# A change to a kernel

A Trainium2 kernel in raw Bass. Each change is traced through the code before it is run; then its result is given, and at the end why.

## The inputs

From the reference program:

~~~python
D_MODEL = 1024
BATCH = 1
SEQ = 1024
DEPTH = 1
MEM_TOKENS = 256
EPS = 1e-6
GLA_HEADS = 4
GLA_DK = 64
GLA_DV = 128
GLA_GATE_RANK = 16
GLA_GATE_NORM = 16.0
GLA_CHUNK = 64
MLA_HEADS = 8
MLA_Q_RANK = 256
MLA_KV_RANK = 128
MLA_NOPE = 64
MLA_ROPE = 32
MLA_QK = MLA_NOPE + MLA_ROPE
MLA_V = 64
ROPE_THETA = 10000.0
Q_BLOCK = 128
XA_HEADS = 4
XA_HEAD_DIM = 128
D_FF = 2816
CONV_W = 3
GLA_QK_W = GLA_HEADS * GLA_DK
GLA_V_W = GLA_HEADS * GLA_DV
MLA_OUT_W = MLA_HEADS * MLA_V
MIX_WIDTH = GLA_V_W + MLA_OUT_W
IN_SPLITS = (GLA_QK_W, GLA_QK_W, GLA_V_W, GLA_GATE_RANK, GLA_V_W, MLA_Q_RANK, MLA_KV_RANK, MLA_ROPE)
IN_WIDTH = int(sum(IN_SPLITS))
IN_SPLIT_POINTS = tuple(int(p) for p in np.cumsum(IN_SPLITS)[:-1])
DEPTH_2 = 2
CHUNK = 64
QBLOCK = 128
MAX_STREAM_OFFSET = 4096
D_SSD = D_MODEL
SSD_HEADDIM = 64
SSD_HEADS = D_SSD // SSD_HEADDIM
SSD_GROUPS = 4
D_STATE = 128
SSD_CONV = 4
SSD_CHUNK = CHUNK
D_CONV = D_MODEL
CONF_KERNEL = 31
DIFF_HEADS = 8
DIFF_DK = 64
def setup_inputs(seed=0):
    out = dict(first_inputs(seed))
    for name, value in second_inputs(seed + 1).items():
        if name != "x":
            out[name + "_2"] = value
    return out
def setup_inputs(seed=0):
    import zlib
    import numpy as np
    out = dict(_drawn_inputs(seed))
    spreads = {}
    factors = {'norm_mix': 2.765,
     'gla_out_norm': 5.186,
     'mla_q_a_norm': 8.0,
     'mla_kv_a_norm': 8.0,
     'mla_q_norm': 8.0,
     'mla_k_norm': 8.0,
     'norm_xa': 8.0,
     'norm_mem': 8.0,
     'xa_q_norm': 8.0,
     'xa_k_norm': 8.0,
     'norm_ffn': 3.36,
     'ffn_conv_b': 5.027,
     'a_conv_b_2': 25.656,
     'a_d_skip_2': 165.812,
     'a_dw_b_2': 6.758,
     'a_ln_w_2': 36.339,
     'a_ln_b_2': 64.0,
     'c_q_norm_w_2': 6.177,
     'c_k_norm_w_2': 5.464,
     'c_lq1_2': 38.576,
     'c_lk1_2': 64.0,
     'c_lq2_2': 2.827,
     'c_lk2_2': 23.245,
     'c_subln_w_2': 189.902,
     'a_norm_w_2': 4.607,
     'a_dt_bias_2': 46.655,
     'a_a_log_2': 27.16,
     'a_ssd_norm_w_2': 41.311}
    for name, (base, spread) in spreads.items():
        noise = np.random.default_rng([zlib.crc32(name.encode()), seed]).standard_normal(out[name].shape)
        drawn = base * np.exp(spread * noise) if base else spread * noise
        out[name] = __import__('jax').numpy.asarray(drawn.astype(out[name].dtype))
    for name, factor in factors.items():
        out[name] = (out[name] * factor).astype(out[name].dtype)
    return out
~~~

## The kernel

This version passes the check below. Parts that the changes do not touch are left out, as marked.

~~~python
from contextlib import ExitStack
import numpy as np
import concourse.bass as bass
from concourse import mybir
ALU = mybir.AluOpType
ACT = mybir.ActivationFunctionType
AX = mybir.AxisListType.X
F32 = mybir.dt.float32
F32R = mybir.dt.float32r
I32 = mybir.dt.int32
U32 = mybir.dt.uint32
P = 128
# ... lines 13 to 38 left out
STREAM = {}
# ... lines 40 to 47 left out
N_STREAM = _at
# ... lines 49 to 68 left out
    def __call__(self, ins, wait=True):
# ... lines 70 to 76 left out
        self.before, self.per, self.base = self.n, per, trip * per
# ... lines 78 to 104 left out
def stream_splits(k, pool, first, last):
    three_d = lambda ap: ap.rearrange("p (q c) -> p q c", c=P)
    one = k.ones.unsqueeze(1).broadcast_to([P, KD, P])
    if first == 0:
        pool.wait_ge(k.const_loaded, 64)
    def split(n, slot, turn):
        pool.wait_ge(k.w_loaded[slot], turn * 16 + 16)
        if not isinstance(n, int) or n >= 2:
            pool.wait_ge(k.lin_done, n - 1)
        pool.tensor_tensor(three_d(k.w_hi[slot][:]), three_d(k.w_raw[slot][:]), one, ALU.mult).then_inc(k.w_split, 1)
        pool.wait_ge(k.w_split, n * 2 + 1)
        pool.tensor_tensor(k.w_lo[slot][:], k.w_raw[slot][:], k.w_hi[slot][:].bitcast(F32),
                           ALU.subtract).then_inc(k.w_split, 1)
    over_tiles(pool, first, last, split)
# ... lines 119 to 176 left out
        for j in range(1, KD) if self.early is None else ():
            dve.wait_ge(self.squared, KD * self.u + j + 1)
            if j > 1:
                dve.wait_ge(self.summed, (KD - 1) * self.u + j - 1)
            dve.tensor_tensor(acc, sq[0] if j == 1 else acc, sq[j % 2], ALU.add).then_inc(self.summed, 1)
        dve.wait_ge(self.root, 2 * self.u + 2)
        for j in range(KD + 1):
            if j < KD:
                if j >= 2:
                    dve.wait_ge(self.lo, KD * self.u + j - 1)
                dve.scalar_tensor_tensor(full[j % 2], self.x[:, j, :], self.k.cols[:, self.gain + j:self.gain + j + 1],
                                         self.rstd, ALU.mult, ALU.mult).then_inc(self.full, 1)
            if j >= 1:
                dve.wait_ge(self.hi, KD * self.u + j)
                dve.tensor_tensor(self.x_lo[:, j - 1, :], full[(j - 1) % 2], self.x_hi[:, j - 1, :].bitcast(F32),
                                  ALU.subtract).then_inc(self.lo, 1)
    def on_tensor(self, pe):
        if self.early is None:
            pe.wait_ge(self.summed, (KD - 1) * (self.u + 1))
            total = self.scratch[2]
        else:
            pe.wait_ge(self.early.summed, KD - 1)
            total = self.early.acc
        for c in range(0, self.width, HALF):
            w = min(HALF, self.width - c)
            mm = pe.matmul(self.k.aux[:, c:c + w], self.k.ones, total[:, c:c + w], start=True, stop=True)
        mm.then_inc(self.total, 1)
def block_projections(k):
    a, b = STREAM["w_in"]
    x_hi, x_lo, projA, projG = k.x_hi, k.x_lo, k.projA, k.projG
    scratch = [projG[:, j, :] for j in (8, 9, 10, 6, 7)]
    norm = Norm(k, k.h, COLS["norm_mix"], x_hi, x_lo, scratch, projG[:, 11, :], loaded=k.x_loaded)
    tables_ready = k.sem("tables_ready")
    table_steps = k.sem("table_steps")
    angles = k.sem("angles")
    with k.nc.Block() as block:
        @block.sync
        def _(sp):
            for dst, src in ((k.cols, k.dram["cols"]), (k.rows, k.dram["rows"]), (k.mats, k.dram["mats"]),
                             (k.pos, k.dram["pos"])):
                sp.dma_start(dst[:], src).then_inc(k.const_loaded, 16)
            sp.dma_start(k.h[:, 0, :], k.dram["x"][:, 0, :]).then_inc(k.x_loaded[0], 16)
            stream_loads(k, sp, 0, 1)
            for j in range(1, KD):
                sp.dma_start(k.h[:, j, :], k.dram["x"][:, j, :]).then_inc(k.x_loaded[j], 16)
# ... lines 222 to 228 stand in the diff
            norm.on_tensor(pe)
            def tile(n, slot, turn):
                linear_tile(k, pe, n, slot, turn, x_hi, x_lo, KD, ready=norm.ready if isinstance(n, int) and n == 0 else None)
            over_tiles(pe, a, b, tile)
        @block.scalar
        def _(act):
            act.wait_ge(k.const_loaded, 64)
            act.wait_ge(k.eps_set, 2)
            norm.on_scalar(act)
            act.wait_ge(angles, 4)
            for n, t in enumerate(k.rope):
                act.activation(t[:], t[:], ACT.Sin).then_inc(tables_ready, 1)
            def silu_gate(n, slot, turn):
                act.wait_ge(k.lin_done, n + 1)
                settle(k, act)
                act.activation(projG[:, n - 4, :], k.acc[:, slot, :], ACT.Silu).then_inc(k.acc_free[slot], 1)
            over_tiles(act, 12, 16, silu_gate)
        @block.vector
        def _(dve):
            dve.memset(k.eps[:, 0:1], EPS).then_inc(k.eps_set, 1)
            dve.memset(k.eps[:, 1:2], LN_EPS).then_inc(k.eps_set, 1)
            dve.wait_ge(k.const_loaded, 64)
            for j in range(KD):
                dve.wait_ge(k.x_loaded[j], 16)
            norm.on_vector(dve)
            step = Steps(dve, table_steps)
            step(dve.tensor_copy(k.posf[:], k.pos[:]))
            for which, (row, half) in enumerate((("inv1", MLA_ROPE // 2), ("inv2", ROT // 2))):
                inv = k.rows[:, ROWS[row]:ROWS[row] + half]
                ang, n = (projG[:, 8 + s, 0:TT * half].rearrange("p (t c) -> p t c", t=TT) for s in (0, 1))
                step(dve.tensor_tensor(ang, inv.unsqueeze(1).broadcast_to([P, TT, half]),
                                       k.posf[:, which * TT:(which + 1) * TT].unsqueeze(2).broadcast_to([P, TT, half]), ALU.mult))
                for quarter in (0, 1):
                    out = k.rope[2 * which + quarter]
                    magic = 12582912.0
                    step(dve.tensor_scalar(n, ang, 1.0 / (2 * np.pi), 0.25 * quarter, ALU.mult, ALU.add))
                    step(dve.tensor_scalar(n, n, magic, magic, ALU.add, ALU.subtract))
                    src = ang
                    for part in (TURN_1, TURN_2, TURN_3):
                        step(dve.scalar_tensor_tensor(out[:], n, -part, src, ALU.mult, ALU.add))
                        src = out[:]
                    step(dve.tensor_scalar(out[:], out[:], 0.5 * np.pi * quarter, 3.1415925, ALU.add, ALU.min))
                    dve.tensor_scalar(out[:], out[:], -3.1415925, None, ALU.max).then_inc(angles, 1)
                    dve.wait_ge(angles, 2 * which + quarter + 1)
            def evacuate(n, slot, turn):
                dve.wait_ge(k.lin_done, n + 1)
                settle(k, dve)
                dst = projA[:, n, :] if isinstance(n, int) and n < 4 else projG[:, n - 4, :]
                dve.tensor_copy(dst, k.acc[:, slot, :]).then_inc(k.acc_free[slot], 1)
            for n in range(4):
                evacuate(n, n % 2, n // 2)
            over_tiles(dve, 4, 12, evacuate)
class Split:
    def __init__(self, k, name, src, x_hi, x_lo, kt, loaded=None):
        self.src, self.x_hi, self.x_lo, self.kt, self.loaded = src, x_hi, x_lo, kt, loaded
        self.hi, self.lo = k.own(f"{name}_hi"), k.own(f"{name}_lo")
        self.ready = (self.lo, 0)
    def on_scalar(self, act):
        if self.loaded is not None:
            act.wait_ge(self.loaded, 16)
        for q in range(self.kt):
            act.activation(self.x_hi[:, q, :], self.src[:, q, :], ACT.Copy).then_inc(self.hi, 1)
    def on_vector(self, dve):
        for q in range(self.kt):
            dve.wait_ge(self.hi, q + 1)
            dve.tensor_tensor(self.x_lo[:, q, :], self.src[:, q, :], self.x_hi[:, q, :].bitcast(F32),
                              ALU.subtract).then_inc(self.lo, 1)
def block_residual(k, name, x_hi, x_lo, kt, split=None, reload=None, store=None, squares=None):
    a, b = STREAM[name]
    reloaded, stored, summed = k.residual_sems
    done, k.residuals = k.residuals * KD, k.residuals + 1
    with k.nc.Block() as block:
        @block.sync
        def _(sp):
            if reload is not None:
                sp.dma_start(reload[0][:], reload[1]).then_inc(reloaded, 16)
            stream_loads(k, sp, a + 2, min(b + 2, N_STREAM))
            if reload is not None:
                sp.wait_ge(reloaded, 16)
            if store is not None:
                for j in range(KD):
                    sp.wait_ge(summed, done + j + 1)
                    sp.dma_start(store[:, j, :], k.h[:, j, :]).then_inc(stored, 16)
# ... lines 312 to 318 stand in the diff
                linear_tile(k, pe, n, slot, turn, x_hi, x_lo, kt,
                            ready=split.ready if split is not None and isinstance(n, int) and n == a else None)
            tile(a, a % 2, a // 2)
            over_tiles(pe, a + 1, b, tile)
        @block.scalar
        def _(act):
            if split is not None:
                split.on_scalar(act)
            for j in range(KD) if squares is not None else ():
                act.wait_ge(summed, done + j + 1)
                squares.square(act, j, k.h[:, j, :])
        @block.vector
        def _(dve):
            if split is not None:
                split.on_vector(dve)
            def add(n, slot, turn):
                dve.wait_ge(k.lin_done, n + 1)
                h = k.h[:, n - a, :]
                dve.tensor_tensor(h, h, k.acc[:, slot, :], ALU.add).then_inc(summed, 1)
                dve.wait_ge(summed, n - a + (done + 1))
                dve.sem_inc(k.acc_free[slot], 1)
            if squares is None:
                over_tiles(dve, a, b, add)
            else:
                for j in range(KD):
                    add(a + j, (a + j) % 2, (a + j) // 2)
                    if j:
                        squares.add(dve, j - 1)
                squares.add(dve, KD - 1)
    if split is not None:
        k.release()
def newton_rsqrt(step, r, mean, t):
    dve = step.eng
    step(dve.tensor_tensor(t, r, r, ALU.mult))
    step(dve.tensor_tensor(t, t, mean, ALU.mult))
    step(dve.tensor_scalar(t, t, -0.5, 1.5, ALU.mult, ALU.add))
    step(dve.tensor_tensor(r, r, t, ALU.mult))
def block_gla(k):
    projA, projG, mix = k.projA, k.projG, k.mix
    t1, t2, t3 = (k.at(f"gla_t{i}", 32 + 4 * i, [P, SEQ]) for i in range(3))
    states = k.at("gla_states", 44, [P, SEQ // GLA_CHUNK, GLA_DV])
    k_end = k.at("gla_k_end", 52, [P, TT, P])
    v_tok = k.at("gla_v_tok", 56, [P, TT, 2 * GLA_DV])
    att = k.at("gla_att", 128, [P, 2, 2 * P])
    o_sb = k.at("gla_o", 130, [P, 2, 2 * GLA_DV])
# ... lines 364 to 758 left out
                dve.wait_ge(s["qk_turned"], h * 2 + 2)
                dve.tensor_copy(kT[:], acc[0:MLA_QK, 1, :]).then_inc(s["kT_ready"], 1)
                for t in range(TT):
                    dve.wait_ge(s["scores"], h * TT + (t + 1))
                    if t >= 2:
                        dve.wait_ge(s["exped"], h * TT + (t - 1))
                    dve.tensor_reduce(st[:, 28 + t % 2, 0:1], acc[:, t % 2, 0:(t + 1) * P], AX, ALU.max).then_inc(s["row_max"], 1)
                    dve.wait_ge(s["row_max"], h * TT + (t + 1))
                    dve.tensor_scalar(st[:, 24 + t % 2, 0:1], st[:, 28 + t % 2, 0:1], -scale, None, ALU.mult).then_inc(s["maxed"], 1)
                    if t:
                        for i in range(FIRST_GROUP[t - 1], FIRST_GROUP[t]):
                            if i % 2 == 0:
                                copy_turned(dve, h, i)
                    if more and t >= 4 and t < 7:
                        (mean_squares, gain_and_rotate, normalise)[t - 4](h + 1)
                for i in range(FIRST_GROUP[TT - 1], NG):
                    if i % 2 == 0:
                        copy_turned(dve, h, i)
                dve.wait_ge(s["pv_done"], h * NG + NG)
                step(dve.reciprocal(st[:, 27, :], st[:, 26, :]))
                dve.tensor_tensor(o_tok[:, :, bass.ds(h * MLA_V, MLA_V)],
                                  aux[:, 3 * HALF:4 * HALF].rearrange("p (t c) -> p t c", t=TT), wide(st[:, 27, :], MLA_V),
                                  ALU.mult).then_inc(s["o_read"], 1)
            mean_squares(0)
            gain_and_rotate(0)
            normalise(0)
            PER = 23
            with dve.Fori(0, MLA_HEADS - 1) as h:
                step.enter(h, PER)
                attention(h, True)
                step.leave(MLA_HEADS - 1)
            attention(MLA_HEADS - 1, False)
            for j in range(4):
                dve.wait_ge(s["o_turned"], j + 1)
                dve.tensor_copy(mix[:, 4 + j, :], acc[:, j % 2, :]).then_inc(s["mixed"], 1)
    k.release()
def block_memory(k):
    a, b = STREAM["xa_kv"]
    mem, m_hi, m_lo = k.mem, k.mem_hi, k.mem_lo
    norm = Norm(k, mem, COLS["norm_mem"], m_hi, m_lo, [k.mem_scratch[:, i, :] for i in range(5)],
                k.mem_scratch[:, 5, :], width=MEM, loaded=[k.mem_loaded] * KD)
    kk, v = k.xk, k.xv_f
    with k.nc.Block() as block:
        @block.sync
        def _(sp):
            sp.dma_start(mem[:], k.dram["mem"]).then_inc(k.mem_loaded, 16)
# ... lines 805 to 811 stand in the diff
            def tile(n, slot, turn):
                linear_tile(k, pe, n, slot, turn, m_hi, m_lo, KD, width=MEM,
                            ready=norm.ready if isinstance(n, int) and n == a else None)
            tile(a, a % 2, a // 2)
            over_tiles(pe, a + 1, b, tile)
        @block.scalar
        def _(act):
            norm.on_scalar(act)
        @block.vector
        def _(dve):
            dve.wait_ge(k.mem_loaded, 16)
            norm.on_vector(dve)
            def evacuate(n, slot, turn):
                dve.wait_ge(k.lin_done, n + 1)
                dst = (kk if n - a < 4 else v)[:, (n - a) % 4, :]
                dve.tensor_copy(dst, k.acc[:, slot, 0:MEM]).then_inc(k.acc_free[slot], 1)
            for n in range(a, b):
                evacuate(n, n % 2, n // 2)
def block_cross(k):
    a, b = STREAM["xa_q"]
    x_hi, x_lo, kk, v_f = k.x_hi, k.x_lo, k.xk, k.xv_f
    q = k.at("xa_qs", 80, [P, XA_HEADS, SEQ])
    sc = k.at("xa_scratch", 96, [P, 6, SEQ])
    norm = Norm(k, k.h, COLS["norm_xa"], x_hi, x_lo, [sc[:, i, :] for i in range(5)], sc[:, 5, :], early=k.squares)
    pr = k.at("xa_p", 96, [P, 2, XA_HEADS * MEM])
    pT = k.at("xa_pT", 104, [P, 2, SEQ])
    v = k.at("xa_v", 112, [P, 2, XA_HEADS * P])
    sq2 = k.at("xa_sq", 116, [P, 2, SEQ])
    rs = k.at("xa_rs", 124, [P, SEQ])
    krs = k.at("xa_krs", 128, [P, SEQ])
    ksq = k.at("xa_ksq", 132, [P, SEQ])
    st = k.at("xa_st", 136, [P, 32])
    acc, aux = k.acc, k.aux
    scale = XA_HD ** -0.5
    names = ("q_squared q_total q_root q_chain v_turned v_copied k_squared k_total k_root k_normed q_normed scores maxed exped "
             "normed turned copied done split_hi split_lo").split()
    s = {n: k.own(f"x_{n}") for n in names}
    with k.nc.Block() as block:
        @block.sync
        def _(sp):
# ... lines 852 to 858 stand in the diff
            def head_sum(j):
                pe.wait_ge(s["q_squared"], j + 1)
                pe.wait_ge(norm.root, 2 * norm.u + 2)
                if j >= 2:
                    pe.wait_ge(s["q_root"], 2 * (j - 1))
                for c in (0, HALF):
                    mm = pe.matmul(aux[:, (j % 2) * SEQ + c:(j % 2) * SEQ + c + HALF], k.ones, sq2[:, j % 2, c:c + HALF], start=True, stop=True)
                mm.then_inc(s["q_total"], 1)
            for j in range(XA_HEADS):
                n = a + j
                linear_tile(k, pe, n, n % 2, n // 2, x_hi, x_lo, KD, ready=norm.ready if j == 0 else None)
                if j:
                    head_sum(j - 1)
            head_sum(XA_HEADS - 1)
            pe.wait_ge(s["k_squared"], 1)
            pe.wait_ge(s["q_root"], 2 * XA_HEADS)
            for c in (0, HALF):
                mm = pe.matmul(aux[:, c:c + HALF], k.ones, ksq[:, c:c + HALF], start=True, stop=True)
            mm.then_inc(s["k_total"], 1)
            for m in range(2):
                for h in range(XA_HEADS):
                    mm = pe.transpose(aux[:, SEQ + m * HALF + h * P:SEQ + m * HALF + (h + 1) * P], v_f[:, h, m * P:(m + 1) * P], k.ident)
            mm.then_inc(s["v_turned"], 1)
            pe.wait_ge(s["k_normed"], 1)
            pe.wait_ge(s["q_normed"], XA_HEADS)
            pe.wait_ge(s["v_copied"], 1)
            def scores(t):
                if t >= 2:
                    pe.wait_ge(s["exped"], 4 * (t - 1))
                for h in range(XA_HEADS):
                    mm = pe.matmul(acc[:, t % 2, h * MEM:(h + 1) * MEM], q[:, h, t * P:(t + 1) * P], kk[:, h, :], start=True, stop=True)
                mm.then_inc(s["scores"], 1)
            scores(0)
            for t in range(TT):
                if t + 1 < TT:
                    scores(t + 1)
                pe.wait_ge(s["normed"], t + 1)
                if t:
                    pe.wait_ge(s["copied"], t)
                for m in range(2):
                    for h in range(XA_HEADS):
                        at = m * HALF + h * P
                        mm = pe.transpose(aux[:, at:at + P], pr[:, t % 2, h * MEM + m * P:h * MEM + (m + 1) * P], k.ident)
                mm.then_inc(s["turned"], 1)
                pe.wait_ge(s["copied"], t + 1)
# ... lines 904 to 957 left out
                n = a + j
                dve.wait_ge(s["q_root"], 2 * j + 2)
                dve.scalar_tensor_tensor(q[:, j, :], k.acc[:, n % 2, :], k.cols[:, COLS["xaq_norm"]:COLS["xaq_norm"] + 1], rs[:],
                                         ALU.mult, ALU.mult).then_inc(s["q_normed"], 1)
                dve.wait_ge(s["q_normed"], j + 1)
                dve.sem_inc(k.acc_free[n % 2], 1)
            dve.wait_ge(s["k_root"], 2)
            kf = kk[:].rearrange("p h c -> p (h c)")
            dve.scalar_tensor_tensor(kf, kf, k.cols[:, COLS["xak_norm"]:COLS["xak_norm"] + 1], krs[:], ALU.mult, ALU.mult).then_inc(s["k_normed"], 1)
            def lower(t):
                dve.wait_ge(s["split_hi"], t + 1)
                cols = slice(t * P, (t + 1) * P)
                dve.tensor_tensor(x_lo[:, 0:XA_HEADS, cols], aux[:, SEQ + (t % 2) * HALF:SEQ + (t % 2 + 1) * HALF].rearrange("p (h c) -> p h c", h=XA_HEADS),
                                  x_hi[:, 0:XA_HEADS, cols].bitcast(F32), ALU.subtract).then_inc(s["split_lo"], 1)
            for t in range(TT):
                r = t % 2
                dve.wait_ge(s["scores"], t + 1)
                step(dve.tensor_reduce(st[:, 16:20], acc[:, r, :].rearrange("p (h c) -> p h c", h=XA_HEADS), AX, ALU.max))
                dve.tensor_scalar(st[:, 4 * r:4 * r + 4], st[:, 16:20], -scale, None, ALU.mult).then_inc(s["maxed"], 1)
                dve.wait_ge(s["exped"], 4 * (t + 1))
                step(dve.reciprocal(st[:, 20:24], st[:, 8 + 4 * r:12 + 4 * r]))
                pv = pr[:, r, :].rearrange("p (h c) -> p h c", h=XA_HEADS)
                dve.tensor_tensor(pv, pv, st[:, 20:24].unsqueeze(2).broadcast_to([P, XA_HEADS, MEM]), ALU.mult).then_inc(s["normed"], 1)
                dve.wait_ge(s["turned"], t + 1)
                dve.tensor_copy(pT[:, r, :], aux[:, 0:SEQ]).then_inc(s["copied"], 1)
                if t:
                    lower(t - 1)
            lower(TT - 1)
    k.release()
def block_ffn_in(k, part):
    a, b = STREAM[f"ffn_gu{part}"]
    tiles = FFN_PARTS[part]
    first_tile = sum(FFN_PARTS[:part])
    x_hi, x_lo, g_hi, g_lo = k.x_hi, k.x_lo, k.g_hi, k.g_lo
    gate = k.at(f"ffn_gate{part}", 128, [P, SEQ + 2])
    conv = k.at(f"ffn_conv{part}", 132.25, [P, SEQ])
    prod = k.at(f"ffn_prod{part}", 136.25, [P, SEQ])
    norm = None
    if part == 0:
        sc = k.at("ffn_scratch", 64, [P, 6, SEQ])
        norm = Norm(k, k.h, COLS["norm_ffn"], x_hi, x_lo, [sc[:, i, :] for i in range(5)], sc[:, 5, :], early=k.squares)
    s = k.ffn_sems
    with k.nc.Block() as block:
        @block.sync
        def _(sp):
# ... lines 1003 to 1009 stand in the diff
                norm.on_tensor(pe)
            def tile(n, slot, turn):
                linear_tile(k, pe, n, slot, turn, x_hi, x_lo, KD,
                            ready=norm.ready if norm is not None and isinstance(n, int) and n == a else None)
            tile(a, a % 2, a // 2)
            over_tiles(pe, a + 1, b, tile)
        @block.scalar
        def _(act):
            if norm is not None:
                norm.on_scalar(act)
            act.wait_ge(s["padded"], part + 1)
            with act.Fori(0, tiles) as i:
                act.wait_ge(k.lin_done, i * 2 + (a + 1))
                act.wait_ge(s["conved"], i + (first_tile + part + 1))
                act.activation(gate[:, 2:SEQ + 2], k.acc[:, a % 2, :], ACT.Copy).then_inc(k.acc_free[a % 2], 1)
                act.wait_ge(s["conved"], i + (first_tile + part + 2))
                act.activation(conv[:], conv[:], ACT.Silu).then_inc(s["silued"], 1)
                act.wait_ge(s["producted"], i + (first_tile + 1))
                settle(k, act)
                act.activation(g_hi[:, i, :], prod[:], ACT.Copy).then_inc(s["hi"], 1)
        @block.vector
        def _(dve):
            if norm is not None:
                norm.on_vector(dve)
            step = Steps(dve, s["chain"], 2 * first_tile)
            dve.memset(gate[:, 0:2], 0.0).then_inc(s["padded"], 1)
            dve.wait_ge(s["padded"], part + 1)
            dve.sem_inc(s["conved"], 1)
            with dve.Fori(0, tiles) as i:
                step.enter(i, 2)
                w = [k.cols[:, bass.ds(i * 3 + (COLS["fconv_w"] + 3 * first_tile + c), 1)] for c in range(3)]
                bias = k.cols[:, bass.ds(i + (COLS["fconv_b"] + first_tile), 1)]
                dve.wait_ge(k.acc_free[a % 2], i + (a // 2 + 1))
                step(dve.tensor_scalar(conv[:], gate[:, 0:SEQ], w[0], bias, ALU.mult, ALU.add))
                step(dve.scalar_tensor_tensor(conv[:], gate[:, 1:SEQ + 1], w[1], conv[:], ALU.mult, ALU.add))
                dve.scalar_tensor_tensor(conv[:], gate[:, 2:SEQ + 2], w[2], conv[:], ALU.mult, ALU.add).then_inc(s["conved"], 1)
                dve.wait_ge(k.lin_done, i * 2 + (a + 2))
                dve.wait_ge(s["silued"], i + (first_tile + 1))
                dve.tensor_tensor(prod[:], conv[:], k.acc[:, (a + 1) % 2, :], ALU.mult).then_inc(s["producted"], 1)
                dve.wait_ge(s["producted"], i + (first_tile + 1))
                dve.wait_ge(s["hi"], i + (first_tile + 1))
                dve.tensor_tensor(g_lo[:, i, :], prod[:], g_hi[:, i, :].bitcast(F32), ALU.subtract).then_inc(k.acc_free[(a + 1) % 2], 1)
                step.leave(tiles)
def block_conv_branch(k):
    a, b = STREAM["conf_in"]
    x_hi, x_lo, uc, z = k.x_hi, k.x_lo, k.uc, k.z
    PAD = CONF_K - 1
    sig = k.at("conf_sig", 128, [P, SEQ])
    upad = k.at("conf_upad", 132, [P, SEQ + PAD])
    sc = k.at("conf_scratch", 64, [P, 6, SEQ])
    mu = k.at("conf_mu", 128, [P, SEQ])
    rstd = k.at("conf_rstd", 132, [P, SEQ])
    sq = k.at("conf_sq", 136, [P, SEQ])
    norm = Norm(k, k.h, COLS["a_norm"], x_hi, x_lo, [sc[:, i, :] for i in range(5)], sc[:, 5, :], early=k.squares)
    s = {n: k.own(f"c_{n}") for n in
                           "padded gated taps u_read conved total mean centred squared total2 root scaled silued gated2".split()}
    s["spilled"] = k.own("c_spilled")
    acc, aux = k.acc, k.aux
    with k.nc.Block() as block:
        @block.sync
        def _(sp):
            stream_loads(k, sp, a + 2, b + 2)
            for j in range(KD):
                sp.wait_ge(s["gated2"], j + 1)
                sp.dma_start(k.spill[:, j, :], uc[:, j, :]).then_inc(s["spilled"], 16)
# ... lines 1075 to 1081 stand in the diff
            def tile(n, slot, turn):
                linear_tile(k, pe, n, slot, turn, x_hi, x_lo, KD,
                            ready=norm.ready if isinstance(n, int) and n == a else None)
            tile(a, a % 2, a // 2)
            over_tiles(pe, a + 1, b, tile)
            for j in range(KD):
                pe.wait_ge(s["conved"], j + 1)
                for c in (0, HALF):
                    mm = pe.matmul(aux[:, c:c + HALF], k.ones, uc[:, j, c:c + HALF], start=j == 0, stop=j == KD - 1)
            mm.then_inc(s["total"], 1)
            for j in range(KD):
                pe.wait_ge(s["squared"], j + 1)
                for c in (0, HALF):
                    mm = pe.matmul(aux[:, SEQ + c:SEQ + c + HALF], k.ones, sq[:, c:c + HALF], start=j == 0, stop=j == KD - 1)
                mm.then_inc(s["total2"], 1)
        @block.scalar
        def _(act):
            norm.on_scalar(act)
            def gates(j, i, u):
                n, turn = i * 6 + (a + 3 * u), i * 3
                act.wait_ge(k.lin_done, n + 2)
                act.wait_ge(s["u_read"], j + 1)
                slot = (a + 3 * u + 1) % 2
                act.activation(sig[:], acc[:, slot, :], ACT.Sigmoid).then_inc(s["gated"], 1)
                act.wait_ge(s["gated"], j + 1)
                act.sem_inc(k.acc_free[slot], 1)
                slot = (a + 3 * u + 2) % 2
                act.wait_ge(k.lin_done, n + 3)
                settle(k, act)
                act.activation(z[:, j, :], acc[:, slot, :], ACT.Silu).then_inc(k.acc_free[slot], 1)
            with act.Fori(0, KD // 2) as i:
                gates(i * 2, i, 0)
                gates(i * 2 + 1, i, 1)
            load_log_exp(act)
            act.wait_ge(s["total"], 1)
            act.activation(mu[:], aux[:, 0:SEQ], ACT.Copy, scale=1.0 / D).then_inc(s["mean"], 1)
            for j in range(KD):
                act.wait_ge(s["centred"], j + 1)
                if j:
                    act.wait_ge(s["total2"], j)
                act.activation(sq[:], uc[:, j, :], ACT.Square).then_inc(s["squared"], 1)
            act.wait_ge(s["total2"], KD)
            act.activation(rstd[:], aux[:, SEQ:2 * SEQ], ACT.Ln, scale=1.0 / D, bias=k.eps[:, 1:2]).then_inc(s["root"], 1)
            act.wait_ge(s["root"], 1)
            act.activation(rstd[:], rstd[:], ACT.Exp, scale=-0.5).then_inc(s["root"], 1)
# ... lines 1127 to 1159 left out
            dve.wait_ge(s["mean"], 1)
            for j in range(KD):
                dve.tensor_tensor(uc[:, j, :], uc[:, j, :], mu[:], ALU.subtract).then_inc(s["centred"], 1)
            dve.wait_ge(s["root"], 2)
            dve.wait_ge(s["centred"], KD)
            for j in range(KD + 1):
                if j < KD:
                    dve.tensor_tensor(uc[:, j, :], uc[:, j, :], rstd[:], ALU.mult).then_inc(s["scaled"], 1)
                if j:
                    dve.wait_ge(s["silued"], j)
                    dve.tensor_tensor(uc[:, j - 1, :], uc[:, j - 1, :], z[:, j - 1, :], ALU.mult).then_inc(s["gated2"], 1)
    k.release()
def block_ssd(k):
    a_dt, a = STREAM["dt_in"]
    b = STREAM["ssd_in"][1]
    x_hi, x_lo, y = k.x_hi, k.x_lo, k.y_a
    cv = k.at("ssd_cv", 96, [P, 4, SEQ])
    raw = k.at("ssd_raw", 112, [P, SEQ + 3])
    xtok = k.at("ssd_xtok", 116.25, [P, TT, 256])
    btok = k.at("ssd_btok", 124.25, [P, TT, P])
    d4 = k.at("ssd_d4", 128.25, [P, 4, P])
    dec = k.at("ssd_dec", 130.25, [P, 4, P])
    cbm = k.at("ssd_cbm", 132.25, [P, P])
    xdt = k.at("ssd_xdt", 132.75, [P, 4, 64])
    xde = k.at("ssd_xde", 133.75, [P, 4, 64])
    t1 = k.at("ssd_t1", 134.75, [P, 4, 64])
    ysb = k.at("ssd_ysb", 135.75, [P, 4, 64])
    state = k.at("ssd_state", 136.75, [P, 4, 64])
    tab = k.at("ssd_tab", 137.75, [P, 9, P])
    dt, da, cs, ecs, dend, cdec, w1, w2, w3 = (tab[:, i, :] for i in range(9))
    a_neg = k.at("ssd_a", 142.25, [P, 16])
    four = lambda ap: ap.rearrange("p (h c) -> p h c", h=4)
    decs = (dec[:], four(raw[:, P:P + 4 * P]))
    xdts = (xdt[:], four(raw[:, 5 * P:7 * P]))
    xdes = (xde[:], four(tab[:, 6:8, :].rearrange("p a c -> p (a c)")))
    acc, aux = k.acc, k.aux
    accf = acc.rearrange("p s c -> p (s c)")
    names = ("dt_out dt_turned dt_act dt_dve da_ready sums tables z_done raw_copied raw_read conved silued turned xcopied "
             "ops d4_ready cbr dec_ready exped mixed xd_ready y_done state_ready ysb_ready yT mult sq_done sq_sum gtotal groot gdone bcopied pad state_read").split()
    s = {n: k.own(f"s_{n}") for n in names}
    def heads(ap, g, c, n):
        return ap.rearrange("p (t h) -> p t h", h=SSD_HEADS)[:, c, bass.ds(g * 4, 4)].unsqueeze(2).broadcast_to([P, 4, n])
    with k.nc.Block() as block:
        @block.sync
        def _(sp):
            stream_loads(k, sp, a_dt + 2, b + 2)
        @block.gpsimd
        def _(pool):
            stream_splits(k, pool, a_dt, b)
        @block.tensor
        def _(pe):
            linear_tile(k, pe, a_dt, a_dt % 2, a_dt // 2, x_hi, x_lo, KD)
            pe.wait_ge(s["dt_out"], 1)
            for t in range(TT):
                mm = pe.transpose(aux[:, t * 16:(t + 1) * 16], cv[0:16, 0, t * P:(t + 1) * P], k.ident[0:16, 0:16])
            mm.then_inc(s["dt_turned"], 1)
            pe.wait_ge(s["da_ready"], 1)
            pe.matmul(aux[:, HALF:HALF + P], k.upto, da, start=True, stop=True)
            pe.matmul(aux[:, 2 * HALF:2 * HALF + P], k.ones, da, start=True, stop=True).then_inc(s["sums"], 1)
            pe.wait_ge(s["tables"], 4)
            with pe.Fori(0, SSD_GROUPS) as g:
                for i in range(6):
                    linear_tile(k, pe, g * 6 + (a + i), (a + i) % 2, g * 3 + (a + i) // 2, x_hi, x_lo, KD)
                pe.wait_ge(s["silued"], g * 4 + 4)
                pe.wait_ge(s["gdone"], g * 2 + 2)
                for r in range(2):
                    for t in range(4):
                        for j in range(2):
                            mm = pe.transpose(aux[:, t * 256 + j * P:t * 256 + (j + 1) * P], cv[:, j, (4 * r + t) * P:(4 * r + t + 1) * P], k.ident)
                    mm.then_inc(s["turned"], 1)
                    if r == 0:
                        for t in range(TT):
                            mm = pe.transpose(aux[:, SEQ + t * P:SEQ + (t + 1) * P], cv[:, 2, t * P:(t + 1) * P], k.ident)
                        mm.then_inc(s["turned"], 1)
                        pe.wait_ge(s["xcopied"], g * 2 + 1)
                pe.wait_ge(s["xcopied"], g * 2 + 2)
                pe.wait_ge(s["bcopied"], g + 1)
                pe.wait_ge(s["z_done"], g * 2 + 2)
                def decays(c):
                    cols = slice(c * P, (c + 1) * P)
                    pe.wait_ge(s["d4_ready"], g * TT + (c + 1))
                    if c:
                        pe.wait_ge(s["mixed"], g * TT + c)
                    pe.matmul(accf[:, 0:P], cv[:, 2, cols], cv[:, 3, cols], start=True, stop=True)
                    pe.matmul(accf[:, HALF:2 * HALF], k.ones, d4[:].rearrange("p h c -> p (h c)"), start=True, stop=True).then_inc(s["cbr"], 1)
                def back(c):
                    pe.wait_ge(s["ysb_ready"], g * TT + (c + 1))
                    if c == 4:
                        pe.wait_ge(s["mult"], g * 4 + 2)
                    for j in range(2):
                        mm = pe.transpose(aux[:, (2 + j) * HALF + (c % 4) * P:(2 + j) * HALF + (c % 4 + 1) * P],
                                          ysb[:, 2 * j:2 * j + 2, :].rearrange("p h c -> p (h c)"), k.ident)
                    mm.then_inc(s["yT"], 1)
                decays(0)
                for c in range(TT):
                    if c + 1 < TT:
                        decays(c + 1)
# ... lines 1257 to 1275 left out
        def _(act):
            load_log_exp(act)
            act.wait_ge(k.lin_done, a_dt + 1)
            act.activation(cv[0:16, 0, :], acc[0:16, a_dt % 2, :], ACT.Copy).then_inc(s["dt_out"], 1)
            act.wait_ge(s["dt_out"], 1)
            act.sem_inc(k.acc_free[a_dt % 2], 1)
# ... lines 1282 to 1420 left out
                                dve.wait_ge(s["z_done"], g * 2 + 2)
                            dve.tensor_tensor(yy, yy, aux[:, (2 + j) * HALF:(3 + j) * HALF], ALU.mult).then_inc(s["mult"], 1)
                dve.wait_ge(s["sq_done"], g * 2 + 2)
                dve.tensor_tensor(cv[:, 0, :], cv[:, 0, :], cv[:, 1, :], ALU.add).then_inc(s["sq_sum"], 1)
                dve.wait_ge(s["groot"], g * 2 + 2)
                dve.wait_ge(s["mult"], g * 4 + 4)
                for j in range(2):
                    yy = y[:, g * 2 + j, :]
                    dve.scalar_tensor_tensor(yy, yy, k.cols[:, bass.ds(g * 2 + (COLS["ssd_norm"] + j), 1)], cv[:, 1, :],
                                             ALU.mult, ALU.mult).then_inc(s["gdone"], 1)
                step.leave(SSD_GROUPS)
    k.release()
def block_diff(k):
    a, b = STREAM["odd_in"]
    x_hi, x_lo, o = k.x_hi, k.x_lo, k.o_diff
    raw = k.at("diff_raw", 96, [P, 3, SEQ])
    qn = k.at("diff_qn", 108, [P, SEQ])
    kn = k.at("diff_kn", 112, [P, SEQ])
    vt = k.at("diff_v", 116, [P, TT, P])
    e = k.at("diff_e", 120, [P, 2, SEQ])
    zt = k.at("diff_z", 128, [P, 2, 256])
    sq = k.at("diff_sq", 130, [P, 2, 256])
    pT = k.at("diff_pT", 132, [P, 2, HALF])
    osb = k.at("diff_osb", 136, [P, TT, P])
    rt = k.at("diff_rt", 140, [P, 4, 2, 32])
    st = k.at("diff_st", 141, [P, 96])
    osq = k.at("diff_osq", 141.5, [P, P])
    sc = k.at("diff_scratch", 96, [P, 6, SEQ])
    lam = k.at("diff_lam", 142, [P, 2 * DIFF_DK + 8])
    norm = Norm(k, k.h, COLS["c_norm"], x_hi, x_lo, [sc[:, i, :] for i in range(5)], sc[:, 5, :], early=k.squares)
    acc, aux = k.acc, k.aux
    scale = DIFF_DK ** -0.5
    names = ("lam_steps lam_act copied half_done silued v_turned v_copied z_turned z_copied chain act_chain ss_in ss_out z_ready qk_turned qn_ready kn_ready "
             "scores maxed exped weighed turned pt0 pt1 pv_done o_read ostat oscaled o_turned mixed init").split()
    s = {n: k.own(f"d_{n}") for n in names}
    cosT, sinT = k.rope[3], k.rope[2]
    gains = k.rows[:, ROWS["diff_qk"]:ROWS["diff_qk"] + 256]
    streamed, turned = aux[:, 0:HALF], aux[:, HALF:3 * HALF]
    turned_bank = (aux[:, HALF:2 * HALF], aux[:, 2 * HALF:3 * HALF])
    weighed = aux[:, 3 * HALF:3 * HALF + P]
    V, GATE, Q, K = range(4)
    neg_lam, c_lam, c_eps = (lam[:, 2 * DIFF_DK + i:2 * DIFF_DK + i + 1] for i in (4, 5, 6))
    with k.nc.Block() as block:
        @block.sync
        def _(sp):
# ... lines 1466 to 1472 stand in the diff
            def half(h, i, c, ready=None):
                n = h * 4 + (a + i)
                slot = (a + i) % 2
                if c == 0:
                    pe.wait_ge(k.w_split, n * 2 + 2)
                if ready is None:
                    pe.wait_ge(s["copied"], h * 8 + (2 * i + c))
                cols = slice(c * HALF, (c + 1) * HALF)
                for q in range(KD):
                    if ready is not None:
                        pe.wait_ge(ready[0], ready[1] + q + 1)
                    mm = product3(pe, streamed, k.w_hi[slot][:, q * P:(q + 1) * P], k.w_lo[slot][:, q * P:(q + 1) * P],
                                  x_hi[:, q, cols], x_lo[:, q, cols], q == 0, q == KD - 1)
                mm.then_inc(k.lin_done if c else s["half_done"], 1)
            def scores(h, t):
                for m in range(2):
                    if t:
                        pe.wait_ge(s["exped"], h * 16 + (2 * t - 1 + m))
                    r = slice(64 * m, 64 * m + 64)
                    masked_scores(pe, acc[:, m], qn[r, t * P:(t + 1) * P], kn[r], t, k.ident, k.blocked).then_inc(s["scores"], 1)
            def turn(h, i):
                t, g = GROUPS[i]
                bb = i % 2
                pe.wait_ge(s["weighed"], h * TT + (t + 1))
                if i >= 2:
                    pe.wait_ge((s["pt0"], s["pt1"])[bb], h * (NG // 2) + i // 2)
                for j, kb in enumerate(g):
                    mm = pe.transpose(turned_bank[bb][:, j * P:(j + 1) * P], e[:, 0, kb * P:(kb + 1) * P], k.ident)
                mm.then_inc(s["turned"], 1)
            def weigh(h, i):
                t, g = GROUPS[i]
                bb = i % 2
                pe.wait_ge((s["pt0"], s["pt1"])[bb], h * (NG // 2) + (i // 2 + 1))
                if g[0] == 0 and t:
                    pe.wait_ge(s["o_read"], h * TT + t)
                for j, kb in enumerate(g):
                    mm = pe.matmul(weighed, pT[:, bb, j * P:(j + 1) * P], vt[:, kb, :], start=kb == 0, stop=kb == t)
                mm.then_inc(s["pv_done"], 1)
            def stage(h, more):
                pe.wait_ge(s["copied"], h * 8 + 8)
                pe.wait_ge(s["init"], h + 1)
                for t in range(TT):
                    mm = pe.transpose(turned[:, t * P:(t + 1) * P], raw[:, 2, t * P:(t + 1) * P], k.ident)
                mm.then_inc(s["v_turned"], 1)
                if more:
# ... lines 1518 to 1793 left out
        k.w_split, k.lin_done = k.sem("w_split"), k.sem("lin_done")
# ... lines 1795 to 1863 left out
def lay_out(i):
# ... lines 1865 to 1891 left out
    assert stream.shape[0] == N_STREAM
# ... lines 1893 to 1904 left out
    before = r[:, None] <= r[None, :]
# ... lines 1906 to 1927 left out
~~~

## The check

Each version is built for the chip and then run in the instruction-level simulator with its race detector on. The run must end, and the outputs must be finite and agree with the reference within bounds. A version can fail by a data race, a semaphore race, a deadlock, NaN or inf, wrong values, a read of memory that it has not written, or a refusal by the build. The simulator fills memory that was never written with NaN and refuses most reads of bytes that still belong to an earlier tile.

## Change 1, to the kernel above

~~~diff
--- before.py
+++ after.py
@@ -222,7 +222,7 @@
             stream_loads(k, sp, 1, b + 2)
         @block.gpsimd
         def _(pool):
-            stream_splits(k, pool, a, b)
+            stream_splits(k, pool, a + 1 if a else 0, min(b + 1, N_STREAM))
         @block.tensor
         def _(pe):
             pe.wait_ge(k.const_loaded, 64)
@@ -312,7 +312,7 @@
                 sp.wait_ge(stored, 16 * KD)
         @block.gpsimd
         def _(pool):
-            stream_splits(k, pool, a, b)
+            stream_splits(k, pool, a + 1 if a else 0, min(b + 1, N_STREAM))
         @block.tensor
         def _(pe):
             def tile(n, slot, turn):
@@ -805,7 +805,7 @@
             stream_loads(k, sp, a + 2, b + 2)
         @block.gpsimd
         def _(pool):
-            stream_splits(k, pool, a, b)
+            stream_splits(k, pool, a + 1 if a else 0, min(b + 1, N_STREAM))
         @block.tensor
         def _(pe):
             norm.on_tensor(pe)
@@ -852,7 +852,7 @@
             stream_loads(k, sp, a + 2, b + 2)
         @block.gpsimd
         def _(pool):
-            stream_splits(k, pool, a, b)
+            stream_splits(k, pool, a + 1 if a else 0, min(b + 1, N_STREAM))
         @block.tensor
         def _(pe):
             norm.on_tensor(pe)
@@ -1003,7 +1003,7 @@
             stream_loads(k, sp, a + 2, b + 2)
         @block.gpsimd
         def _(pool):
-            stream_splits(k, pool, a, b)
+            stream_splits(k, pool, a + 1 if a else 0, min(b + 1, N_STREAM))
         @block.tensor
         def _(pe):
             if norm is not None:
@@ -1075,7 +1075,7 @@
             sp.wait_ge(s["spilled"], 16 * KD)
         @block.gpsimd
         def _(pool):
-            stream_splits(k, pool, a, b)
+            stream_splits(k, pool, a + 1 if a else 0, min(b + 1, N_STREAM))
         @block.tensor
         def _(pe):
             norm.on_tensor(pe)
@@ -1466,7 +1466,7 @@
             stream_loads(k, sp, a + 2, b + 2)
         @block.gpsimd
         def _(pool):
-            stream_splits(k, pool, a, b)
+            stream_splits(k, pool, a + 1 if a else 0, min(b + 1, N_STREAM))
         @block.tensor
         def _(pe):
             norm.on_tensor(pe)
~~~

### Trace

1. The hunks, in order. Each alters the tile range given to `stream_splits`, from `a, b` to `a + 1 if a else 0, min(b + 1, N_STREAM)`.
 - Hunk 1, `block_projections`: with `a` = 0 the range becomes 0 to b inclusive.
 - Hunk 2, `block_residual`: a+1 to b, clamped at the end of the stream.
 - Hunk 3, `block_memory`: the same shift.
 - Hunk 4, `block_cross`: the same.
 - Hunk 5, `block_ffn_in`: the same.
 - Hunk 6, `block_conv_branch`: the same.
 - Hunk 7, `block_diff`: the same.
 All touch `w_raw`, `w_hi`, `w_lo` (two slots each) and the semaphores `w_split`, `w_loaded`, `lin_done`. No PSUM bank, shape or allocation changes.

2. Meaning of the counts. Splitting tile n makes two increments, both `.then_inc(k.w_split, 1)`, with `pool.wait_ge(k.w_split, n * 2 + 1)` between them. Pool is the only printed producer. After tiles 0..n are split once each, the value is 2n+2. The consumer in `block_diff` waits `pe.wait_ge(k.w_split, n * 2 + 2)`. The body of `linear_tile` is left out, but it is the counterpart consumer of the same tiles.

3. Hunk 1: can the extra tile b deadlock? SP runs `stream_loads(k, sp, 1, b + 2)`, which covers tiles up to b+1, so tile b is loaded in this block. Pool waits `lin_done >= b - 1`, meaning tiles 0..b-2 are finished. PE finishes those from splits 0..b-2. With b = 16 (silu tiles run 12 to 16): tile 16 uses slot 0 and waits `lin_done >= 15`, so tile 14, the last user of slot 0, is done. Tile 15 sits in slot 1 and is untouched. The wait is reachable and protects the slot.

4. Hunk 1: first trips. Tiles 0 and 1 have no `lin_done` wait, as before, and `first == 0` still triggers `pool.wait_ge(k.const_loaded, 64)`. At the end `w_split` = 2·16+2 = 34. The next changed block in stream order starts at tile 17, whose mid-wait is 35. This is consistent.

5. Hunk 2: does the first tile still reach PE? PE runs `tile(a, a % 2, a // 2)` with the split from the preceding block, at 2a+2. Pool goes on with a+1. In `block_residual` the load call is `stream_loads(k, sp, a + 2, min(b + 2, N_STREAM))`, so tile b, when it exists, is loaded here. For the last block b = `N_STREAM`, the clamp gives a+1 to b-1, and nothing past the stream is split. The scheme closes for neighbours that are both changed.

6. Do `w_hi` and `w_lo` survive the blocks without a stream, such as `block_gla`, while holding tile b? Their addresses are left out. Printed scratch areas reach about 142.5 KiB (`diff_lam`, `ssd_a`). This cannot be settled from the printed lines and carries little weight.

7. Hunks 3, 4 and 5. `block_memory`, `block_cross` and `block_ffn_in` all load `a + 2` to `b + 2`, so tile b is present. The argument of step 3 applies: the slot of b was last read by b-2, and `lin_done >= b-1` covers it. In `block_ffn_in` the `acc_free` signals are independent of the splits. These close.

8. Hunk 6 and its successor. Does every caller of `stream_splits` follow the shift? `block_ssd` is not in the diff and still reads `stream_splits(k, pool, a_dt, b)`. It has no norm of its own and uses `x_hi, x_lo` at once in `linear_tile(k, pe, a_dt, a_dt % 2, a_dt // 2, x_hi, x_lo, KD)`, with no `ready`. It therefore consumes the normalised input made by `block_conv_branch`, and its loads start at `a_dt + 2`, where conv's `b + 2` stops. So conv's b is `a_dt`. The driver that calls the blocks is left out, but any changed predecessor in the stream ends by splitting its own b, the same tile.

9. Run the border with numbers, taking `a_dt` = N. In conv, pool splits tiles up to N. Its last increments take `w_split` to 2N+2, with `w_hi[N%2]` and `w_lo[N%2]` filled. In `block_ssd` pool takes tile N again: `w_loaded[slot]` at `turn * 16 + 16` is met; `lin_done >= N-1` is met since conv finished tile N-1. It issues the `ALU.mult` into `w_hi[N%2]`. Then `pool.wait_ge(k.w_split, 2N+1)` passes at once, because the value is already 2N+2. The subtract reads `w_hi[N%2]` with nothing ordering it after the write just issued.

10. PE side. For tile N a wait of 2N+2 on `w_split` is already satisfied at the start of the block. PE reads `w_hi` and `w_lo` of slot N%2 while pool rewrites both. Neither `lin_done` nor any other printed wait holds pool back until PE has read tile N: the pool wait for N is N-1 only. Is the rewrite harmless because the bytes might be the same? First, `w_raw[N%2]` may be reloaded: SP's load of tile N+2 goes into that same slot. The guard in `stream_loads` is left out, but a guard counting the split of N would be met too, since the count is already 2N+2, so the second split could read changing bytes. Second, equal bytes are still an unordered write and read. The Trainium skill says engines are independent and unsynchronised access to the same memory is a hazard; a Block boundary before both accesses does not order them against each other.

11. Later tiles in `block_ssd`. After the repeat, `w_split` is 2N+4. For tile N+1 the needed counts are 2N+3 and 2N+4, both already reached. So PE may read slot (N+1)%2 before pool writes it, and the lead of two increments persists through the Fori. PE then reads the weights of tile N-1, or half-written ones, wherever pool is late. Every tile in the block is unguarded, not only the first.

12. The end of `block_ssd`. Pool stops at b-1, with `w_split` at 2b+2. The following residual starts at a+1 = b+1. Tile b is split by nobody, yet its count 2b+2 is met. PE multiplies by the slot's stale tile b-2. That would give wrong values rather than a hang, since the surplus cancels the missing increments. From there the counts agree again.

13. Hunk 7, `block_diff`: `half` waits `n * 2 + 2` for its own tiles, first tile split by the preceding block under the changed scheme, and the loads reach b+1. Its pool waits on `lin_done`, which `half` increments for c = 1. This closes.

14. Weighing. No deadlock arises, because every wait gets at least its count. Could it count as a semaphore race? The `w_split` increments come from one engine in order, so the surplus makes waits pass too early rather than letting different producers meet one. First met, and certain on every schedule, is the unordered rewrite of `w_hi[a_dt % 2]` in `block_ssd` against both PE's read and pool's own subtract. The stale tile after the block comes later. The forecast is a data race at the start of `block_ssd`.

Verdict before the run: it fails with a data race (chance of passing: 3 in 100).

### Result

The version failed with a data race.

~~~text
RaceCondition: Single-core race (core 0)
WRITE(w_hi0) without proper synchronization with prior op READ(w_hi0) which is PE instruction #7713, but this WRITE is only synchronized with PE instructions through #7711.
Prior Instruction I-8403 :  PE Matmult out=[dt.float32@acc_set:[[2048, 128], [1, 512]]] in=[dt.float32r@x4_lo_7007_set:[[8192, 128], [1, 512]], dt.float32r@w_hi0_set:[[1024, 128], [1, 128]]] start_tensor_calc=False stop_tensor_calc=False tile_size=(128, 128) tile_position=(0, 0) 
Current Instruction I-8371 :  PL TensorTensor wait:S[lin_done]>=R[Pool_tmp_8368] out=[dt.float32r@w_hi0_set:[[1024, 128], [1, 1024]]] in=[dt.float32@w_raw0_set:[[1024, 128], [1, 1024]], dt.float32@mats_set+128:[[640, 128], [0, 8], [1, 128]]] op=AluOpType.mult  update:S[w_split]++1
~~~

## Trying a fix

Step 10 found this fault. The message's Pool `ALU.mult` I-8371 rewrites `w_hi0`, waiting only on `lin_done`; PE read #7713 (I-8403) lies beyond synchronised #7711. It is likely tile `a_dt` in `block_ssd`, whose split range needs both ends shifted.

~~~diff
--- before.py
+++ after.py
@@ -1206,5 +1206,5 @@
         @block.gpsimd
         def _(pool):
-            stream_splits(k, pool, a_dt, b)
+            stream_splits(k, pool, a_dt + 1, min(b + 1, N_STREAM))
         @block.tensor
         def _(pe):
~~~

`block_ssd` then starts where its predecessor stopped and hands tile b on to the next residual. The range keeps its length, `w_split` stays at two per tile, and the loads already reach b+1. The remaining risks are the left-out `over_tiles` with shifted parity and the unseen addresses of the split buffers. The run got past the earlier shifted blocks, which speaks for both. Chance of passing: 88 in 100.

The patched version passed the check.

The run confirms that shifting both ends of the range in `block_ssd` clears the race and builds; it was not run on a chip. The patch cures the fault and gives up nothing. The patch alters only that call and the version passes, which places the message in `block_ssd`. That the tile is `a_dt` is inferred from the message's numbers, and the parity of `over_tiles` rests on left-out lines. "Waiting only on `lin_done`" is false for the code: `pool.wait_ge(k.w_loaded[slot], turn * 16 + 16)` also stands before the write, though it orders nothing after PE.

## Why change 1 failed

The rule that decides the case comes from the Trainium skill's overview: unsynchronised access by two engines to the same memory is a hazard. Before the change each tile was split once, and PE's count of 2n+2 could be met only after that split. A chip would be harmed: in the failing version the surplus of two also lets PE multiply by tile b−2's weights where tile b is due. That follows from the code (not run).

The trace in hindsight. The trace's forecast was right. Steps 8 to 10 decided it: the unshifted call in `block_ssd`, the handover at `a_dt`, and a Pool wait of N−1 that does not cover PE's read of tile N. Recounted, the values 34, 35, 2N+2, 2N+4 and 2b+2 hold. The "So conv's b is `a_dt`" of step 8 does not follow from the load ranges: the printed blocks after the first load from their start plus 2 to their end plus 2, whatever their neighbour. The step's last sentence, that any changed predecessor splits the same tile, carries the argument. The result settles the doubt in step 10 whether the rewrite counts as a race. Step 2 leans on the left-out body of `linear_tile`, step 10 guesses at the guard in `stream_loads`, and step 6 leaves addresses open; the patched version's pass makes a clobbered handover tile unlikely. The second fault, tile b never split (step 12), is absent from the patched version, whose range ends at `min(b + 1, N_STREAM)`.

To carry over. When a producer's tile range is shifted one ahead across blocks that share a running semaphore count, list every caller and check that each tile is produced exactly once. A caller left unshifted rewrites its first tile under the reader and skips the tile after its last.
